# A change to a kernel

A Trainium2 kernel in raw Bass. Each change is traced through the code before it is run; then its result is given, and at the end why.

## The inputs

From the reference program:

~~~python
D_MODEL = 1024
BATCH = 1
SEQ = 1024
DEPTH = 1
DEC_BATCH = 8
DEC_SEQ = 8
PAST_LEN = 8192
PAGE_SIZE = 128
RW_HEAD = 64
RW_HEADS = D_MODEL // 128
RW_DIM = RW_HEADS * RW_HEAD
RW_DECAY_LORA = 64
RW_A_LORA = 64
RW_GATE_LORA = 128
RW_LN_EPS = 64e-5
RW_COLS = 3 * RW_DIM + RW_DECAY_LORA + RW_A_LORA + RW_GATE_LORA
SSM_DIM = D_MODEL
SSM_HEAD = 64
SSM_HEADS = SSM_DIM // SSM_HEAD
SSM_GROUPS = 2
SSM_STATE = 128
SSM_CONV = 4
SSM_CHUNK = 128
SSM_CONV_DIM = SSM_DIM + 2 * SSM_GROUPS * SSM_STATE
SSM_COLS = SSM_DIM + SSM_CONV_DIM + SSM_HEADS
GATE_COLS = 2 * D_MODEL
IN_COLS = RW_COLS + SSM_COLS + GATE_COLS
PEER_HEADS = 8
PEER_NKEYS = 128
PEER_EXPERTS = PEER_NKEYS * PEER_NKEYS
PEER_TOPK = 16
PEER_DKEY = 256
PEER_BLOCK = 128
NORM_EPS = 1e-6
kernel_name = 'rwkv7_mamba2_peer_hybrid_step'
~~~

The reference program's inputs, by name, type and shape:

~~~text
x_prompt: float32 [1, 1024, 1024]
x_sample: float32 [8, 8, 1024]
c_prompt: float32 [1, 1024]
c_sample: float32 [8, 1024]
state_shift: float32 [1, 8, 1024]
state_wkv: float32 [1, 8, 8, 64, 64]
state_conv: float32 [1, 8, 3, 1536]
state_ssm: float32 [1, 8, 16, 64, 128]
w_ada: float32 [1, 1024, 6144]
b_ada: float32 [1, 6144]
norm1_g: float32 [1, 1024]
w_in: float32 [1, 1024, 6416]
rw_mu: float32 [1, 1792]
rw_w0: float32 [1, 512]
rw_w2: float32 [1, 64, 512]
rw_a0: float32 [1, 512]
rw_a2: float32 [1, 64, 512]
rw_g2: float32 [1, 128, 512]
rw_k_k: float32 [1, 512]
rw_k_a: float32 [1, 512]
rw_r_k: float32 [1, 8, 64]
rw_ln_w: float32 [1, 512]
rw_ln_b: float32 [1, 512]
ssm_conv_w: float32 [1, 4, 1536]
ssm_conv_b: float32 [1, 1536]
ssm_dt_bias: float32 [1, 16]
ssm_A_log: float32 [1, 16]
ssm_D: float32 [1, 16]
ssm_norm_w: float32 [1, 1024]
w_pa: float32 [1, 512, 1024]
w_pb: float32 [1, 1024, 1024]
w_out: float32 [1, 1024, 1024]
norm2_g: float32 [1, 1024]
peer_wq: float32 [1, 1024, 2048]
peer_keys: float32 [1, 8, 2, 128, 128]
peer_u: float32 [1, 16384, 1024]
peer_v: float32 [1, 16384, 1024]
final_g: float32 [1024]
w_ada_f: float32 [1024, 2048]
b_ada_f: float32 [2048]
~~~

## The kernel

This version passes the check below. Parts that the changes do not touch are left out, as marked.

~~~python
from contextlib import ExitStack
import numpy as np
import concourse.bass as bass
from concourse import mybir
F32 = mybir.dt.float32
F32R = mybir.dt.float32r
I32 = mybir.dt.int32
U32 = mybir.dt.uint32
ALU = mybir.AluOpType
ACT = mybir.ActivationFunctionType
AX = mybir.AxisListType
P = 128
D = 1024
KC = D // P
SEQ = 1024
NSEQ, DSEQ = 8, 8
T = SEQ + NSEQ * DSEQ
TX = 1 + SEQ + NSEQ * (DSEQ + 1)
TXE = TX + TX % 2
NCOND = 1 + NSEQ
# ... lines 21 to 31 left out
CL = 64
NCH = SEQ // CL
# ... lines 34 to 36 left out
PH, NK, TOPK = 8, 128, 16
# ... lines 38 to 42 left out
for _name, _n in (("b_ada", 64), ("norm1_g", 8), ("norm2_g", 8), ("final_g", 8), ("mu_lora", 2),
                  ("conv_w", 48), ("conv_b", 12), ("ssm_norm_w", 8), ("ln_w", 4), ("ln_b", 4)):
    PCOLS[_name] = slice(_at, _at + _n)
# ... lines 46 to 59 left out
        self.sem, self.steps, self.n, self.lead = sem, list(steps), len(steps), lead
# ... lines 61 to 84 left out
class Core:
    def __init__(self, nc, ctx, io):
        self.nc, self.ctx, self.io, self.sems, self.old = nc, ctx, io, [], []
    def sem(self, name):
        self.sems.append(self.nc.alloc_semaphore(name=name))
        return self.sems[-1]
    def retire(self, *living):
        self.old += [s_ for s_ in self.sems if s_ not in living]
        self.sems = list(living)
    def clear_retired(self):
        self.nc.clear_and_free_semaphores(self.old)
        self.old = []
    def twin(self, name, shape, at=None):
        if at is None:
            at = self.nc.sbuf_base - 4 * int(np.prod(shape[1:]))
# ... lines 100 to 105 stand in the diff
    return k.nc.vector.scalar_tensor_tensor(out=k.mod[:, at:at + 8, :], in0=k.mod[:, at:at + 8, :], scalar=1.0,
                                            in1=bc(k.par[:, PCOLS[g]].unsqueeze(2), [P, 8, NCOND]),
                                            op0=ALU.add, op1=ALU.mult)
def phase_start(k, pj, low_at):
    nc, io = k.nc, k.io
    NSMP = NSEQ * DSEQ
    xh, xl = pj.xh, pj.xl
    with ExitStack() as ctx:
        sb = lambda n, s, dt=F32: ctx.enter_context(nc.sbuf_tensor(n, s, dt))
        cT = k.cT
        ce = sb("ce", [P, KC, NCOND])
        w = [sb(f"ada_w{i}", [P, KC, 512]) for i in range(2)]
        row = [sb(f"ada_row{i}", [NCOND, 512]) for i in range(2)]
# ... lines 119 to 123 left out
        ps = [ctx.enter_context(nc.psum_tensor(f"ada_ps{i}", [P, 512], F32)) for i in range(2)]
# ... lines 125 to 153 left out
        with nc.Block() as block:
            @block.sync
            def _(sp):
# ... lines 157 to 160 left out
                sp.dma_start(cT[:, :, :], io["cT"]).then_inc(s_c, 16)
# ... lines 162 to 174 left out
            def _(act):
                act.wait_ge(s_c, 16)
                nc.scalar.activation(ce[:, :, :], cT[:, :, :], ACT.Exp, scale=-1.0).then_inc(s_exp, 1)
                def row_copy(g):
# ... lines 179 to 181 left out
                    nc.scalar.activation(row[g % 2][:, :], ps[g % 2][0:NCOND, :], ACT.Copy).then_inc(s_row, 1)
# ... lines 183 to 202 left out
                nc.scalar.activation(k.shift_out[:, :, 1:NCOND], xe[:, :, 1 + SEQ + DSEQ:TX:DSEQ + 1], ACT.Copy).then_inc(s_last, 1)
            @block.gpsimd
            def _(pool):
                nc.gpsimd.memset(k.ident[:, :], 0.0).then_inc(s_const, 1)
# ... lines 207 to 212 left out
                nc.gpsimd.affine_select(out=k.ident[:, :], in_=k.ident[:, :], compare_op=ALU.not_equal, fill=1.0,
# ... lines 214 to 229 left out
            def _(pe):
                def group(g):
# ... lines 232 to 234 left out
                    for kc in range(KC):
                        mm = nc.tensor.matmul(ps[g % 2][0:NCOND, :], cT[:, kc, :], w[g % 2][:, kc, :],
                                              start=kc == 0, stop=kc == KC - 1)
                    mm.then_inc(s_mm, 1)
                def turn(g):
# ... lines 240 to 242 left out
                    for m in range(4):
                        mm = nc.tensor.matmul(pst[g % 2][:, m * NCOND:(m + 1) * NCOND], row[g % 2][:, m * P:(m + 1) * P],
                                              k.ident[0:NCOND, 0:NCOND], start=True, stop=True)
# ... lines 246 to 261 left out
            def _(dve):
# ... lines 263 to 268 left out
                v.tensor_tensor(cT[:, :, :], cT[:, :, :], ce[:, :, :], ALU.mult).then_inc(s_silu, 1)
# ... lines 270 to 282 left out
                for g in range(G):
                    dve.wait_ge(s_turn, g + 1)
                    v.tensor_tensor(k.mod[:, 4 * g:4 * g + 4, :], pst[g % 2][:, 0:4 * NCOND].rearrange("p (m c) -> p m c", m=4),
                                    bc(k.par[:, 4 * g:4 * g + 4].unsqueeze(2), [P, 4, NCOND]), ALU.add).then_inc(s_mod, 1)
# ... lines 287 to 289 left out
                def modulate(kc):
# ... lines 291 to 294 left out
                    v.tensor_tensor(smp_in(kc), smp_in(kc), bc(a[:, 1:NCOND].unsqueeze(2), [P, NSEQ, DSEQ]),
                                    ALU.mult).then_inc(*MO.inc("samples_scaled"))
                    dve.wait_ge(MO.sem, MO.done("samples_scaled", kc))
                    v.tensor_tensor(smp(kc)[:, :, 1:1 + DSEQ], smp_in(kc), bc(b[:, 1:NCOND].unsqueeze(2), [P, NSEQ, DSEQ]),
                                    ALU.add).then_inc(*MO.inc("samples"))
                def low(kc):
                    dve.wait_ge(s_h, kc + 1)
                    v.tensor_tensor(xl[:, kc, :], xe[:, kc, :], xh[:, kc, :].bitcast(F32), ALU.subtract).then_inc(s_l, 1)
# ... lines 303 to 312 left out
def token_shift(dve, out, ext, mu, sub_done, wait_sub):
    for o, e in zip(out, ext):
        for ov, (prev, cur) in zip(token_views(o), predecessor_views(e)):
            last = dve.tensor_tensor(ov, prev, cur, ALU.subtract)
    last.then_inc(*sub_done)
    wait_sub()
    for o, e, m in zip(out, ext, mu):
        for ov, (_, cur) in zip(token_views(o), predecessor_views(e)):
# ... lines 321 to 331 left out
class Slices:
    def __init__(self, whole, size):
        self.whole, self.size, self.at = whole, size, 0
    def take(self, rows, *dims):
# ... lines 336 to 342 left out
        return ap.rearrange(f"p ({' '.join(names)}) -> p {' '.join(names)}", **dict(zip(names[:-1], dims[:-1])))
class Projection:
    def __init__(self, k, ctx, xh, xl):
        nc = k.nc
        self.k, self.xh, self.xl = k, xh, xl
        sb = lambda n, s, dt=F32: ctx.enter_context(nc.sbuf_tensor(n, s, dt))
# ... lines 349 to 353 left out
        self.ps = ctx.enter_context(nc.psum_tensor("in_ps", [P, 5, 512], F32))
# ... lines 355 to 370 left out
    def split(self, pool, raw, high, low, count):
# ... lines 372 to 374 left out
        g.tensor_tensor(low[:, :, :], raw[:, :, :], high[:, :, :].bitcast(F32), ALU.subtract).then_inc(self.s_low, 1)
    def products(self, wh, wl, cols, parity, parts, ready=None):
        def at(part):
            a, b = EXT_CHUNKS[part]
            return self.ps[0:cols, 4, 256 * parity:256 * parity + b - a] if part == 2 else self.ps[0:cols, 2 * parity + part, 0:b - a]
        passes = [(w, x, kc) for kc in range(KC) for w, x in ((wh, self.xh), (wh, self.xl), (wl, self.xh))]
        for n, (w, x, kc) in enumerate(passes):
            if ready and n % 3 == 0:
                ready(kc)
            for part in parts:
                a, b = EXT_CHUNKS[part]
                mm = self.k.nc.tensor.matmul(at(part), w[:, kc, :], x[:, kc, a:b], start=n == 0, stop=n == len(passes) - 1)
# ... lines 387 to 396 left out
    def out_of_psum(self, cols, parity):
# ... lines 398 to 401 left out
        rest = self.ps[0:cols, 4, 256 * parity:256 * parity + TX - n]
        return ac.activation(self.out[parity][0:cols, n:TX], rest, ACT.Copy)
# ... lines 404 to 424 left out
        one = pool.alloc_register("in_one")
# ... lines 426 to 441 left out
def phase_inputs(k, pj):
    nc, io = k.nc, k.io
    with ExitStack() as ctx:
        keep = ctx.enter_context(nc.sbuf_tensor("pre_keep", [P, T], F32))
        rp = ctx.enter_context(nc.sbuf_tensor("rwp_rp", [P, NPAIR * 8], F32))
        lw = ctx.enter_context(nc.sbuf_tensor("rwp_lw", [P, NPAIR, 2, P], F32))
        SIZE = 3 * TX + 13 * T
        arena = ctx.enter_context(nc.sbuf_tensor("pre_arena", [P, SIZE], F32))
# ... lines 450 to 452 left out
        new = c_.take(P, NXBC, NCOND, PADP)
# ... lines 454 to 497 left out
        with nc.Block() as block:
# ... lines 499 to 543 left out
            def _(pool):
# ... lines 545 to 556 left out
                k.clear_retired()
# ... lines 558 to 594 left out
            def _(act):
# ... lines 596 to 612 left out
                with act.Fori(0, NXBC // 2) as r:
                    for h in range(2):
# ... lines 615 to 622 left out
                        ac.activation(new[:, bass.ds(m, 1), 1:NCOND, :].rearrange("p a s t -> p (a s) t"), smp[:, :, DSEQ:],
# ... lines 624 to 696 left out
            def _(dve):
# ... lines 698 to 721 left out
                for span, lo, hi in ((SL, 0, SEQ), (DSEQ, SEQ, T)):
                    cs_ = rows[:, 1, lo:hi].rearrange("p (c t) -> p c t", t=span)
                    v.tensor_tensor(rows[:, 2, lo:hi].rearrange("p (c t) -> p c t", t=span),
                                    bc(cs_[:, :, span - 1:span], [SH, (hi - lo) // span, span]), cs_, ALU.subtract).then_inc(s_rows, 1)
# ... lines 726 to 750 left out
                with dve.Fori(0, NPAIR) as r:
# ... lines 752 to 766 left out
                    v.tensor_tensor(lprev, cs, sw, ALU.subtract).then_inc(*DV.inc("csx"))
# ... lines 768 to 784 left out
                    v.tensor_copy(k.lam_end[:, r, 0:NCH], lam[:, CL - 1:SEQ:CL])
                    v.tensor_copy(k.lam_end[:, r, NCH:NCH + NSEQ], lam[:, SEQ + DSEQ - 1:T:DSEQ]).then_inc(*DV.inc("ends"))
# ... lines 787 to 793 left out
def halves():
    return slice(0, 64), slice(64, 128)
def make_masks(k, pool, s):
# ... lines 797 to 808 left out
    for rows in halves():
# ... lines 810 to 827 left out
        for i in range(2):
            stage([lambda: g.tensor_copy(k.ident2[rows, i, :], k.ident[rows, rows])])
# ... lines 830 to 845 left out
class RwChunk:
    def __init__(self, k, ctx, tag, h, other=None):
        sb = lambda n, s: ctx.enter_context(k.nc.sbuf_tensor(f"{tag}_{n}{h}", s, F32))
# ... lines 849 to 855 left out
def rw_matrix_pe(k, b, ch, in5, levels, at):
    nc, PE, AC, DV, h = k.nc, b.PE, b.AC, b.DV, ch.h
    ps = b.ps
# ... lines 859 to 873 left out
        mm = nc.tensor.matmul(four(BANK_M)[rows, p_, :], in5[rows, KA, p_, :], in5[rows, BT, p_, :], start=True, stop=True)
# ... lines 875 to 877 left out
    for q, w in enumerate((BT, KT, VV)):
        for p_, rows in heads:
            mm = nc.tensor.matmul(tok[rows, q, p_, :], in5[rows, w, p_, :], k.ident[rows, rows], start=True, stop=True)
# ... lines 881 to 910 left out
def rw_matrix_dve(k, b, ch, kind, levels, at):
# ... lines 912 to 926 left out
    v.tensor_tensor(xy, unit, tmp, ALU.subtract).then_inc(*DV.inc(f"xy0_{h}"))
# ... lines 928 to 933 left out
    for lv in range(1, levels):
# ... lines 935 to 937 left out
        needed = slice(0 if lv < levels - 1 else CL, 2 * CL)
        part = lambda ap: ap[:, :, needed]
        v.tensor_tensor(part(xy), part(xy), part(pq), ALU.subtract).then_inc(*DV.inc(f"xy{lv}_{h}"))
# ... lines 941 to 947 left out
class RwBuffers:
    def __init__(self, k, ctx, tag, levels, chunks, after_pe, after_act, after_dve, sets=1):
        sb = lambda n, s: ctx.enter_context(k.nc.sbuf_tensor(f"{tag}_{n}", s, F32))
# ... lines 951 to 954 left out
        self.ps = ctx.enter_context(k.nc.psum_tensor(f"{tag}_ps", [P, 8, 512], F32))
# ... lines 956 to 959 left out
class RwSampleBuffers:
    def __init__(self, k, ctx, b, chunk, levels):
        self.chunk, self.ps, self.rhs, self.u = chunk, b.ps, b.rhs, b.u
        after = lambda *steps: [f"{s}_0" for s in steps]
# ... lines 964 to 969 left out
        self.y = ctx.enter_context(k.nc.sbuf_tensor("rws_y", [P, NPAIR, CL], F32))
        self.kr = ctx.enter_context(k.nc.sbuf_tensor("rws_kr", [P, 2 * NPAIR, NSEQ, CL], F32))
class RwSampleInput:
    def __init__(self, k, ctx):
        right = lambda n, s: ctx.enter_context(k.nc.sbuf_tensor(f"rws_{n}", s, F32, side="right"))
        self.k, self.in5, self.S = k, right("in", [P, 5, NPAIR, CL]), right("state", [P, NSEQ, NPAIR, CL])
        self.s_in = k.sem("rws_loaded")
    def load(self, eng):
        io = self.k.io
        eng.dma_start(self.in5[:, :, :, :], io["rwc"][NCH]).then_inc(self.s_in, 16)
        eng.dma_start(self.S[:, :, :, :], io["wkvT"].rearrange("s p a v -> p s a v")).then_inc(self.s_in, 16)
class SsdInput:
    def __init__(self, k, ctx, d, csb0):
        right = lambda n, s: ctx.enter_context(k.nc.sbuf_tensor(f"sp_{n}", s, F32, side="right"))
# ... lines 984 to 989 left out
    def load_x(self, eng, c):
        tok = slice(c * SL, (c + 1) * SL)
        eng.dma_start(self.inx[c % 3][:, :, :], self.k.io["xbc"][:, :, tok].rearrange("a p t -> p a t")).then_inc(self.s_x[c % 3], 16)
    def load_rows(self, eng, c):
        tok, h = slice(c * SL, (c + 1) * SL), c % 2
# ... lines 995 to 998 left out
    def load_d(self, eng):
        for q, part in enumerate(halves()):
            eng.dma_start(self.d[part, :], bc(self.k.io["ssm_D"][q:q + 1, :], [64, KC])).then_inc(self.k.s_d, 16)
def phase_rw_prompt(k, rws, ssd):
    nc, io = k.nc, k.io
    BANK_Y, BANK_S, BANK_MOD = 0, 1, 2
    with ExitStack() as ctx:
        b = RwBuffers(k, ctx, "rwc", LEVELS, (0, 1), [], [], [], sets=2)
        PE, AC, DV = b.PE, b.AC, b.DV
        each = lambda steps: [f"{s}_{h}" for h in range(2) for s in steps]
        PS = Progress(k.sem("rwc_pe_state"), *each(["rhs", "u", "row", "y", "s", "turn"]))
        AS = Progress(k.sem("rwc_act_state"), *each(["u", "row", "y"]))
        DS = Progress(k.sem("rwc_dve_state"), *[f"{s}_{h}" for h in range(2) for s in ("rhs", "s_add", "s", "mod")])
        sb = lambda n, s: ctx.enter_context(nc.sbuf_tensor(f"rwc_{n}", s, F32))
        in5 = [k.first_chunk] + [sb(f"in{i}", [P, 5, NPAIR, CL]) for i in range(1, 4)]
# ... lines 1014 to 1023 stand in the diff
        s_y = [k.sem(f"rwc_y{i}_stored") for i in range(2)]
# ... lines 1025 to 1038 stand in the diff
        bs = RwSampleBuffers(k, ctx, b, b.sets[R % 2][0], levels)
        um = nc.alloc_sbuf_tensor_at("rws_um", [P, 2, NPAIR, NSEQ, CL], dtype=F32, offset=ada_at)
        KR_PIECES = 4
        BANK_YS, SBANK = 2, (0, 1, 3, 4)
        s_out = k.sem("rws_stored")
        wait_of = lambda eng: (lambda S_, step: eng.wait_ge(S_.sem, S_.done(step)))
        def at_of(eng, r):
# ... lines 1046 to 1049 left out
        with nc.Block() as block:
            @block.sync
            def _(sp):
                def load_in(c):
                    sp.dma_start(in5[c % 4][:, :, :, :], io["rwc"][c]).then_inc(s_in[c % 4], 16)
                def load_ada(c):
                    sp.dma_start(wa[c % 2][:, :, :], io["w_ada_rest"][c]).then_inc(s_wa[c % 2], 16)
# ... lines 1057 to 1061 left out
                for c in range(NCH):
# ... lines 1063 to 1065 left out
                    if c == NCH - 6:
                        rws.load(sp)
                    if c == NCH - 4:
# ... lines 1069 to 1072 left out
                    if c == NCH - 2:
                        sp.wait_ge(PS.sem, PS.done("y_0", R - 2))
                        ssd.load_rows(sp, 0)
                    if c + 2 < NCH:
                        sp.wait_ge(PS.sem, PS.done(f"row_{h}", r))
                        load_ada(c + 2)
                    if c + 4 < NCH:
# ... lines 1080 to 1086 left out
                sp.dma_start(io["rw_y"][NCH], bs.y[:, :, :]).then_inc(s_out, 16)
                sp.wait_ge(bs.DV.sem, bs.DV.done("s_0"))
                sp.dma_start(io["wkv_out"][1:NCOND].rearrange("s p a v -> p s a v"), rws.S[:, :, :, :]).then_inc(s_out, 16)
                for h in range(2):
                    sp.wait_ge(s_y[h], 16 * R)
                sp.wait_ge(s_wkv, 16)
                sp.wait_ge(s_out, 32)
                sp.wait_ge(s_rows_copied, 16 * COPY_CHUNK * NCH)
# ... lines 1095 to 1123 stand in the diff
                            since(pe, DS, "s_1", r - 1)
                        else:
                            pe.wait_ge(s_init, 1)
                        for p_, rows in heads:
                            nc.tensor.matmul(four(BANK_U)[rows, p_, :], ch.mt[rows, p_, 128:192], ch.tok[rows, 2, p_, :],
                                             start=True, stop=False)
                            mm = nc.tensor.matmul(four(BANK_U)[rows, p_, :], x[rows, KA, p_, :], S[rows, p_, :],
                                                  start=False, stop=True)
                        mm.then_inc(*PS.inc(f"rhs_{h}"))
                        yield
                        at(DS, f"rhs_{h}")
                        for p_, rows in heads:
# ... lines 1136 to 1143 stand in the diff
                            since(pe, DS, "mod_1", r - 1)
                            if r + 1 < R:
# ... lines 1146 to 1152 stand in the diff
                            pass
                        mm.then_inc(*PS.inc(f"row_{h}"))
                        yield
                        at(AS, f"u_{h}")
                        if h:
                            at(AS, "y_0")
                        else:
# ... lines 1160 to 1164 left out
                            mm = nc.tensor.matmul(o_, ch.tok[rows, 2, p_, :], ch.mt[rows, p_, 192:256], start=False, stop=True)
                        mm.then_inc(*PS.inc(f"y_{h}"))
                        yield
                        for p_, rows in heads:
                            o_ = four(BANK_S)[rows, p_, :]
                            nc.tensor.matmul(o_, ch.tok[rows, 0, p_, :], b.u[rows, p_, :], start=True, stop=False)
                            mm = nc.tensor.matmul(o_, ch.tok[rows, 1, p_, :], ch.tok[rows, 2, p_, :], start=False, stop=True)
# ... lines 1172 to 1178 stand in the diff
                def matrix_part(r, ch):
                    c = 2 * r + ch.h
                    pe.wait_ge(s_in[c % 4], 16 * (c // 4) + 16)
                    if ch.h == 0:
                        since(pe, AS, "y_1", r - 2)
                        since(pe, DS, "mod_1", r - 2)
                        since(pe, AC, f"mx{LEVELS - 1}_1", r - 1)
# ... lines 1186 to 1234 left out
            def _(act):
                def state_part(r):
                    at = at_of(act, r)
                    yield
                    for h in range(2):
# ... lines 1240 to 1249 left out
                        nc.scalar.activation(row[:, :], rowp, ACT.Copy).then_inc(*AS.inc(f"row_{h}"))
# ... lines 1251 to 1272 left out
            def _(dve):
                v = nc.vector
                def state_part(r):
                    at = at_of(dve, r)
                    for h in range(2):
# ... lines 1278 to 1293 left out
                        tiles = slice(c * ADA_STEP + ADA_FIRST, (c + 1) * ADA_STEP + ADA_FIRST)
                        v.tensor_tensor(k.mod[:, tiles, :], modp, bc(k.par[:, tiles].unsqueeze(2), [P, ADA_STEP, NCOND]),
# ... lines 1296 to 1308 left out
                def sample_state_part():
# ... lines 1310 to 1326 left out
                    for p_ in range(NPAIR):
                        last = v.tensor_tensor(St[:, :, p_, :], St[:, :, p_, :],
                                               bc(k.lam_end[:, p_, NCH:NCH + NSEQ].unsqueeze(2), [P, NSEQ, CL]), ALU.mult)
# ... lines 1330 to 1338 left out
def phase_ssd_prompt(k, ssd, smp, ob, d, z):
    nc, io = k.nc, k.io
    with ExitStack() as ctx:
        sb = lambda n, s: ctx.enter_context(nc.sbuf_tensor(f"sp_{n}", s, F32))
        two = lambda n, s: [sb(f"{n}{i}", s) for i in range(2)]
# ... lines 1344 to 1352 left out
        S = sb("state", [P, SH, SD])
        ps = ctx.enter_context(nc.psum_tensor("sp_ps", [P, 8, 512], F32))
# ... lines 1355 to 1365 left out
        tok = lambda c: slice(c * SL, (c + 1) * SL)
        with nc.Block() as block:
# ... lines 1368 to 1382 left out
            def _(pe):
                def front(c):
# ... lines 1385 to 1390 left out
                    for i in range(3):
                        mm = nc.tensor.matmul(cview[:, i, :], rows[h][:, i, :], k.ident[0:SH, 0:SH], start=True, stop=True)
                    mm.then_inc(*PF.inc("col"))
                    for g in range(SG):
                        nc.tensor.matmul(bcv[:, 0, g, :], inx[c % 3][:, 8 + g, :], inx[c % 3][:, 10 + g, :], start=True, stop=True)
                        mm = nc.tensor.transpose(bcv[:, 1, g, :], inx[c % 3][:, 8 + g, :], k.ident[:, :])
                    mm.then_inc(*PF.inc("bc"))
                    for i in range(KC):
                        mm = nc.tensor.transpose(xv[:, 2 * i:2 * i + 2, :].rearrange("p h m -> p (h m)"), inx[c % 3][:, i, :], k.ident[:, :])
# ... lines 1400 to 1444 left out
            def _(dve):
                v = nc.vector
                def front(c):
# ... lines 1448 to 1459 left out
                    for g in range(SG):
                        hh = slice(8 * g, 8 * g + 8)
# ... lines 1462 to 1464 left out
                    for g in range(SG):
                        hh = slice(8 * g, 8 * g + 8)
# ... lines 1467 to 1492 left out
        (_, zp), (_, zs) = predecessor_views(k.io["proj"][Z0 + i])
# ... lines 1494 to 1509 left out
class FirstMergeWeights:
    def __init__(self, k):
        self.k = k
        self.wa, self.wal = k.lasting("mg_wa0", [P, NPAIR, P]), k.twin("mg_wa0_rounded", [P, NPAIR, P])
        self.wb, self.wbl = k.lasting("mg_wb0", [P, KC, P]), k.twin("mg_wb0_rounded", [P, KC, P])
        self.s_w = k.sem("mg_w0_loaded")
    def load(self, eng, m, wa, wb, sem):
        eng.dma_start(wa[:, :, :], self.k.io["w_pa"][m]).then_inc(sem, 16)
# ... lines 1518 to 1524 left out
def phase_ssd_samples_and_post(k, smp, oa, ob, d, z, mw):
# ... lines 1526 to 1528 left out
    with ExitStack() as ctx:
        sb = lambda n, s: ctx.enter_context(nc.sbuf_tensor(f"ss_{n}", s, F32))
        inx, rows, csb = smp.inx, smp.rows, smp.csb
        y, gate, bonus = ([sb(f"{n}{i}", [P, T]) for i in range(2)] for n in ("y", "gate", "bonus"))
        S = sb("state", [P, NSEQ, SH, SD])
# ... lines 1534 to 1545 left out
        ps = ctx.enter_context(nc.psum_tensor("ss_ps", [P, 2, 512], F32))
# ... lines 1547 to 1573 left out
        with nc.Block() as block:
            @block.sync
            def _(sp):
# ... lines 1577 to 1579 left out
                mw.load(sp, 0, mw.wa, mw.wb, mw.s_w)
# ... lines 1581 to 1589 left out
            def _(pool):
                k.clear_retired()
# ... lines 1592 to 1600 left out
            def _(pe):
# ... lines 1602 to 1619 left out
                def heads(lo, hi):
                    for i in range(lo, hi):
                        o_ = yv[64 * (i % 2):64 * (i % 2) + 64, i // 2, :]
                        nc.tensor.matmul(o_, xt[0:L, i, :], w[0:L, i, :], start=True, stop=False)
                        for s in range(NSEQ):
                            t = slice(DSEQ * s, DSEQ * s + DSEQ)
# ... lines 1626 to 1637 left out
                for i in range(3):
                    mm = nc.tensor.matmul(cview[0:L, i, :], rows[:, i, :], k.ident[0:SH, 0:SH], start=True, stop=True)
                mm.then_inc(*PE.inc("col"))
                for g in range(SG):
                    nc.tensor.matmul(bcv[0:L, 0, g, 0:L], inx[:, 8 + g, :], inx[:, 10 + g, :], start=True, stop=True)
                    mm = nc.tensor.transpose(bcv[0:L, 1, g, :], inx[:, 8 + g, :], k.ident[:, :])
                mm.then_inc(*PE.inc("bc"))
                for i in range(KC):
                    mm = nc.tensor.transpose(xv[0:L, 2 * i:2 * i + 2, :].rearrange("p h m -> p (h m)"), inx[:, i, :], k.ident[:, :])
# ... lines 1647 to 1760 left out
            def _(dve):
# ... lines 1762 to 1800 left out
                for i in range(SH):
                    last = v.tensor_scalar(w[0:L, i, :], csb[0:L, i, :], col[0:L, 1, i:i + 1], 0.0, ALU.subtract, ALU.min)
# ... lines 1803 to 1806 left out
                for g in range(SG):
                    hh = slice(8 * g, 8 * g + 8)
# ... lines 1809 to 1812 left out
                for g in range(SG):
                    hh = slice(8 * g, 8 * g + 8)
# ... lines 1815 to 1849 left out
def phase_merge(k, oa, ob, x1, xa, rounded, rstd, mw):
# ... lines 1851 to 1853 left out
    with ExitStack() as ctx:
        sb = lambda n, s, dt=F32: ctx.enter_context(nc.sbuf_tensor(f"mg_{n}", s, dt))
        def both(n, s):
            return sb(n, s), k.twin(f"mg_{n}_rounded", s)
        merged, merged_r = both("merged", [P, KC, T])
        wa, wal = zip((mw.wa, mw.wal), both("wa1", [P, NPAIR, P]))
        wb, wbl = zip((mw.wb, mw.wbl), both("wb1", [P, KC, P]))
        wah = [sb(f"wa_high{i}", [P, NPAIR, P], F32R) for i in range(2)]
        wbh = [sb(f"wb_high{i}", [P, KC, P], F32R) for i in range(2)]
        ga, ga_r = zip(*[both(f"ga{i}", [P, T]) for i in range(2)])
        gb, gb_r = zip(*[both(f"gb{i}", [P, T]) for i in range(2)])
# ... lines 1865 to 1869 left out
        ps = [ctx.enter_context(nc.psum_tensor(f"mg_ps{i}", [P, 3, 512], F32)) for i in range(2)]
# ... lines 1871 to 1896 left out
        with nc.Block() as block:
            @block.sync
            def _(sp):
                def load_out(m):
                    sp.dma_start(wo[m % 4], io["w_out"][m]).then_inc(s_wo[m % 4], 16)
                def load_x(i):
                    part = slice(4 * i, 4 * i + 4)
                    sp.dma_start(x1[:, part, :], io["xT"][:, part, :]).then_inc(s_x[i], 16)
                for m in range(KC):
# ... lines 1906 to 1908 left out
                    if m:
                        mw.load(sp, m, wa[h], wb[h], s_w[h])
# ... lines 1911 to 1932 left out
            def _(pool):
                def low(out, raw, high, number):
                    pool.wait_ge(s_wh, number)
                    nc.gpsimd.tensor_tensor(out, raw, as_f(high), ALU.subtract).then_inc(s_wl, 1)
                for m in range(KC):
                    low(wal[m % 2][:, :, :], wa[m % 2][:, :, :], wah[m % 2][:, :, :], 2 * m + 1)
# ... lines 1939 to 1942 left out
            def _(pe):
# ... lines 1944 to 1951 left out
                for m in range(KC):
# ... lines 1953 to 1958 left out
                    product(pf[0], wah[h][:, :, :], wal[h][:, :, :], xa_r[:, :, :], oa_r[:, :, :], NPAIR,
# ... lines 1960 to 1978 left out
            def _(act):
                copy = lambda out, in_: nc.scalar.activation(out, in_, ACT.Copy)
                def high_a(m):
                    act.wait_ge(s_w[m % 2], 32 * (m // 2 + 1))
                    copy(wah[m % 2][:, :, :], wa[m % 2][:, :, :]).then_inc(s_wh, 1)
# ... lines 1984 to 2027 left out
            def _(dve):
                v = nc.vector
                subtract = lambda out, in0, in1: v.tensor_tensor(out, in0, in1, ALU.subtract)
                for p_ in range(NPAIR):
                    dve.wait_ge(s_oh, p_ + 1)
                    subtract(oa_r[:, p_, :], oa[:, p_, :], as_f(xa_r[:, p_, :])).then_inc(s_ol, 1)
                for kc in range(KC):
                    dve.wait_ge(s_oh, NPAIR + kc + 1)
                    subtract(ob_r[:, kc, :], ob[:, kc, :], as_f(x1_r[:, kc, :])).then_inc(s_ol, 1)
# ... lines 2037 to 2046 left out
                for kc in range(KC):
                    dve.wait_ge(s_mh, kc + 1)
                    subtract(merged_r[:, kc, :], merged[:, kc, :], as_f(ob_r[:, kc, :])).then_inc(s_ml, 1)
# ... lines 2050 to 2054 left out
                def scale(m):
# ... lines 2056 to 2060 left out
                    v.tensor_tensor(smp, smp, bc(a[:, 1:NCOND].unsqueeze(2), [P, NSEQ, DSEQ]), ALU.mult).then_inc(s_a, 1)
# ... lines 2062 to 2072 left out
def add_gated(k, dve, x, y, tmp, gate_at, sem, base):
    v = k.nc.vector
    g = k.mod[:, gate_at, :]
    (xp, xs), (yp, ys), (_, ts) = token_views(x), token_views(y), token_views(tmp)
    if base:
        dve.wait_ge(sem, base)
    v.tensor_tensor(ts, ys, bc(g[:, 1:NCOND].unsqueeze(2), [P, NSEQ, DSEQ]), ALU.mult).then_inc(sem, 1)
# ... lines 2080 to 2083 left out
TG = GTILES * P
TD = T - TG
NTILE = -(-T // P)
LAST = T - (NTILE - 1) * P
NEG = -3.0e38
def phase_scores(k, early, x1, rstd, xg, xd, val, idx):
    nc, io = k.nc, k.io
    NQ = 2 * PH
    with ExitStack() as ctx:
        sb = lambda n, s: ctx.enter_context(nc.sbuf_tensor(f"sc_{n}", s, F32))
# ... lines 2094 to 2114 left out
        parts = (("gathered", xg, slice(0, TG), slice(0, TG)), ("dense", xd, slice(0, DP), slice(TG, SEQ)),
                 ("samples", xd, slice(DP, TD), slice(SEQ, T)))
        DV = Progress(k.sem("sc_dve"), "max1", "idx1", "rep1", "max2", "idx2")
        with nc.Block() as block:
# ... lines 2119 to 2218 left out
            def _(dve):
                v = nc.vector
                tiles = [(j, slice(0, LAST if j == NTILE - 1 else P)) for j in range(NTILE)]
                def split(i):
                    dve.wait_ge(s_wh, i + 1)
                    v.tensor_tensor(wl[i % 2][:, :, :], w[i % 2][:, :, :], wh[i % 2][:, :, :].bitcast(F32), ALU.subtract).then_inc(s_wl, 1)
                def scaled(kc):
# ... lines 2226 to 2229 left out
                    v.tensor_tensor(smp, smp, bc(b[:, 1:NCOND].unsqueeze(2), [P, NSEQ, DSEQ]), ALU.add).then_inc(*NR.inc("samples"))
                def low(kc):
                    b = k.mod[:, SH2 + kc, 0:1]
                    for name, x, to, of in parts:
                        dve.wait_ge(NH.sem, NH.done(name, kc))
                        high = x[0][:, kc, to].bitcast(F32)
                        if name == "samples":
                            op = v.tensor_tensor(x[1][:, kc, to], x1[:, kc, of], high, ALU.subtract)
                        else:
                            op = v.scalar_tensor_tensor(out=x[1][:, kc, to], in0=x1[:, kc, of], scalar=b, in1=high,
                                                        op0=ALU.add, op1=ALU.subtract)
# ... lines 2241 to 2250 left out
                for i in range(NQ):
                    s_, top, rest = sc[i % 2], slice(0, 8), slice(8, 16)
# ... lines 2253 to 2269 left out
                    for j, r in tiles:
                        last = v.max(val[r, j, i, rest], s_[r, j, :])
                    last.then_inc(*DV.inc("max2"))
                    done("max2")
                    for j, r in tiles:
                        last = v.max_index(idx[r, j, i, rest], val[r, j, i, rest], s_[r, j, :])
# ... lines 2276 to 2290 left out
    for n, (w, half, kc) in enumerate(passes):
        yield nc.tensor.matmul(out[:, 0:b - a], w[:, kc, :], half[:, kc, a:b], start=n == 0, stop=n == len(passes) - 1)
class EarlyGroups:
# ... lines 2294 to 2302 left out
    def shared_buffers(self, ctx):
        sb = lambda n, dt=F32: ctx.enter_context(self.k.nc.sbuf_tensor(f"eg_{n}", [P, KC, P], dt))
# ... lines 2305 to 2307 left out
    def buffers(self, ctx, x):
        self.x = x
        sb = lambda n, s, dt=F32: ctx.enter_context(self.k.nc.sbuf_tensor(f"eg_{n}", s, dt))
# ... lines 2311 to 2314 left out
    def more_buffers(self, ctx):
        right = lambda n: ctx.enter_context(self.k.nc.sbuf_tensor(f"eg_{n}", [P, KC, P], F32R, side="right"))
# ... lines 2317 to 2319 left out
    def banks(self, ctx, tag, count=RING):
        ps = [ctx.enter_context(self.k.nc.psum_tensor(f"{tag}_psa{i}", [P, 512], F32)) for i in range(count)]
        self.ps = [ps[i % count] for i in range(self.RING)]
# ... lines 2323 to 2332 left out
    def store(self, sp, g, par):
        sp.wait_ge(self.GE.sem, self.GE.now("all", g))
        row = self.k.io["expert_rows"][g]
        sp.dma_start(row[:, 0:ROW_V], self.out[par % 2][:, 0:ROW_V]).then_inc(self.s_st[par % 2], 16)
        sp.dma_start(row[:, ROW_V + D:ROW], self.out[par % 2][:, ROW_V:TG]).then_inc(self.s_st[par % 2], 16)
# ... lines 2338 to 2356 left out
    def low(self, pool, g, par):
        if self.exists(g):
            pool.wait_ge(self.UH.sem, self.UH.now("all", g))
            self.k.nc.gpsimd.tensor_tensor(self.ul[par][:, :, :], self.u[par % 2][:, :, :], self.uh[par][:, :, :].bitcast(F32),
                                           ALU.subtract).then_inc(*self.UL.inc("all"))
# ... lines 2362 to 2364 left out
        for mm in group_products(self.k.nc, self.ps[par], self.uh[par], self.ul[par], self.x, 0, TG):
# ... lines 2366 to 2369 left out
        for _ in self.products(pe, g, par):
# ... lines 2371 to 2378 left out
def phase_topk(k, early, val, idx, selT, where, gates):
# ... lines 2380 to 2382 left out
    with ExitStack() as ctx:
        sb = lambda n, s, dt=F32: ctx.enter_context(nc.sbuf_tensor(f"tk_{n}", s, dt))
# ... lines 2385 to 2397 left out
        ps = [ctx.enter_context(nc.psum_tensor(f"tk_ps{i}", [P, 512], F32)) for i in range(2)]
# ... lines 2399 to 2407 left out
        def select(v, j, jj, slot, n, DV, done, done_before):
            r = slice(0, n)
# ... lines 2410 to 2442 left out
            v.tensor_tensor(prob[r, :, :], best[r, :, :], bc(best[r, :, 0:1], [n, PH, TOPK]), ALU.subtract).then_inc(*DV.inc("off"))
            done(DV, "abf")
            dense = DV is DD
# ... lines 2446 to 2489 left out
        with nc.Block() as block:
# ... lines 2491 to 2512 left out
            def _(act):
# ... lines 2514 to 2517 left out
                def body(j, jj, slot, n, DV, groups):
# ... lines 2519 to 2525 left out
                    if DV is DD:
# ... lines 2527 to 2533 left out
            def _(pe):
                PE.credit(pe)
                def body(j, jj, slot, n, DV, groups):
                    for g, par, _ in groups:
                        early.group(pe, g, par)
                    if DV is DD:
                        pe.wait_ge(DV.sem, DV.now("gate", jj))
                        pe.wait_ge(AC.sem, AC.before("sel", jj))
                        for i in range(3):
                            mm = nc.tensor.transpose(ps[slot][:, i * P:i * P + n], sel[slot][0:n, i, :], k.ident[0:n, 0:n])
# ... lines 2544 to 2546 left out
            def _(dve):
# ... lines 2548 to 2551 left out
                def body(j, jj, slot, n, DV, groups):
                    def done(S_, step):
                        dve.wait_ge(S_.sem, S_.now(step, j if S_ is EX else jj))
# ... lines 2555 to 2562 left out
def phase_spread(k, early, selT):
# ... lines 2564 to 2571 left out
    with ExitStack() as ctx:
        sb = lambda n, s, dt=F32: ctx.enter_context(nc.sbuf_tensor(f"wt_{n}", s, dt))
# ... lines 2574 to 2579 left out
        ps = ctx.enter_context(nc.psum_tensor("wt_ps", [P, BANKS, BATCH, NK], F32))
# ... lines 2581 to 2603 left out
        def slots(n, lo=0, hi=BATCH):
            at = n * BATCH % RING
            return slice(at + lo, at + hi)
# ... lines 2607 to 2712 left out
def phase_experts(k, first, x, where, gates, acc, acc_tok):
    nc, io = k.nc, k.io
    with ExitStack() as ctx:
        sb = lambda n, s, dt=F32: ctx.enter_context(nc.sbuf_tensor(f"ex_{n}", s, dt))
# ... lines 2717 to 2767 left out
        with nc.Block() as block:
            @block.sync
            def _(sp):
                def load(r, more=True):
# ... lines 2772 to 2783 left out
                    for s in range(2):
# ... lines 2785 to 2787 left out
                        sl = slice(grp, grp + 1) if isinstance(grp, int) else bass.ds(grp, 1)
# ... lines 2789 to 2816 left out
            def _(pe):
# ... lines 2818 to 2826 left out
                def v_job(vg, n):
# ... lines 2828 to 2833 left out
                    ch = slice(n * P, (n + 1) * P)
# ... lines 2835 to 2883 left out
            def _(dve):
                v = nc.vector
                subtract = lambda out, in0, in1: v.tensor_tensor(out, in0, in1, ALU.subtract)
                def u_low(r, s):
                    dve.wait_ge(UH.sem, UH.now(f"u{s}", r))
                    subtract(ul[s][:, :, :], u[s][:, :, :], as_f32(uh[s][:, :, :])).then_inc(*UL.inc(f"u{s}"))
                def v_low(r, par, s):
                    dve.wait_ge(VH.sem, VH.now(f"v{s}", r))
                    subtract(vl[s][par][:, :], vt[s][:, :], as_f32(vh[s][par][:, :])).then_inc(*VL.inc(f"v{s}"))
# ... lines 2893 to 2896 left out
                def w_low(r, par, s):
                    dve.wait_ge(WH.sem, WH.now(f"w{s}", r))
                    subtract(wl[s][par][:, :], w[s][:, :], as_f32(wh[s][par][:, :])).then_inc(*WL.inc(f"w{s}"))
                def add(vg, n):
                    if vg is None:
# ... lines 2902 to 2907 left out
                def slot_weight(r, par, i):
# ... lines 2909 to 2913 left out
                    v.tensor_tensor_reduce(out=rows[i][:, at:at + P], in0=rows[i][:, at:at + P], in1=k.ident[:, :],
# ... lines 2915 to 2975 left out
def phase_final(k, acc, acc_tok):
    nc, io = k.nc, k.io
    with ExitStack() as ctx:
        sb = lambda n, s: ctx.enter_context(nc.sbuf_tensor(f"fin_{n}", s, F32))
# ... lines 2980 to 2994 left out
        with nc.Block() as block:
# ... lines 2996 to 3005 left out
            def _(pe):
                def turn(m):
                    if m >= 2:
                        pe.wait_ge(s_res, 4 * (m - 1))
                    for t in range(GTILES):
                        mm = nc.tensor.transpose(turned[m % 2][:, t * P:(t + 1) * P], acc_tok[:, t, m * P:(m + 1) * P], k.ident[:, :])
# ... lines 3012 to 3037 left out
            def _(dve):
                v = nc.vector
                dense = SEQ - TG
                for m in range(KC):
# ... lines 3042 to 3044 left out
                    v.tensor_tensor(smp(tmp[:, :]), smp(acc[:, m, dense:TD]), bc(gt[:, 1:NCOND].unsqueeze(2), [P, NSEQ, DSEQ]),
# ... lines 3046 to 3056 left out
                def samples(m):
                    a, b = k.mod[:, SCF + m, :], k.mod[:, SHF + m, :]
                    part = smp(y[:, m, SEQ:T])
                    dve.wait_ge(s_n, m + 1)
                    v.tensor_tensor(part, part, bc(a[:, 1:NCOND].unsqueeze(2), [P, NSEQ, DSEQ]), ALU.mult).then_inc(s_ys, 1)
                    dve.wait_ge(s_ys, 2 * m + 1)
                    v.tensor_tensor(part, part, bc(b[:, 1:NCOND].unsqueeze(2), [P, NSEQ, DSEQ]), ALU.add).then_inc(s_ys, 1)
# ... lines 3064 to 3068 left out
def program(nc, io):
    with ExitStack() as ctx:
        k = Core(nc, ctx, io)
        for name, shape in (("proj", (PROJ_TILES + 1, P, TX)), ("rwc", (NCH + 1, P, 5, NPAIR, CL)),
                            ("rw_gate", (NPAIR, P, T)), ("rw_bonus", (NPAIR, P, T)), ("rw_y", (NCH + 1, P, NPAIR, CL)),
# ... lines 3074 to 3076 left out
        k.copied = NK - COPY_CHUNK * NCH
        k.par = k.lasting("par", [P, NPAR])
        k.mod = k.lasting("mod", [P, 64, NCOND])
        k.ident = k.lasting("ident", [P, P])
# ... lines 3081 to 3084 left out
        with ExitStack() as until_merge:
# ... lines 3086 to 3101 left out
            with nc.sbuf_tensor("xe_high", [P, KC, TXE], F32R) as xh, nc.sbuf_tensor("xe_low", [P, KC, TXE], F32R) as xl, \
# ... lines 3103 to 3121 left out
            with nc.sbuf_tensor("ssd_z", [P, KC, T], F32) as z:
# ... lines 3123 to 3129 left out
            with nc.sbuf_tensor("mg_oa_high", [P, NPAIR, T], F32, side="right") as xa:
# ... lines 3131 to 3133 left out
        with ExitStack() as mixer:
# ... lines 3135 to 3143 left out
            with nc.sbuf_tensor("x_gathered_high", [P, KC, TG], F32R) as xgh, \
                    nc.sbuf_tensor("x_gathered_low", [P, KC, TG], F32R) as xgl:
                xg = [xgh, xgl]
                with nc.sbuf_tensor("selT", [P, 3, TD], F32) as selT:
                    early.buffers(early_ctx, xg)
                    with nc.sbuf_tensor("val", [P, NTILE, 2 * PH, TOPK], F32) as val, \
                            nc.sbuf_tensor("idx", [P, NTILE, 2 * PH, TOPK], U32) as idx:
# ... lines 3151 to 3167 left out
def _arrays(x):
# ... lines 3169 to 3174 left out
    wa = np.concatenate([f("w_ada")[0], f("w_ada_f")], axis=1)
# ... lines 3176 to 3238 left out
~~~

## The check

Each version is built for the chip and then run in the instruction-level simulator with its race detector on. The run must end, and the outputs must be finite and agree with the reference within bounds. A version can fail by a data race, a semaphore race, a deadlock, NaN or inf, wrong values, a read of memory that it has not written, or a refusal by the build. The simulator fills memory that was never written with NaN and refuses most reads of bytes that still belong to an earlier tile.

## Change 1, to the kernel above

~~~diff
--- before.py
+++ after.py
@@ -100,6 +100,8 @@
         return self.nc.alloc_sbuf_tensor_at(name, shape, dtype=F32R, offset=at)
     def lasting(self, name, shape, dt=F32):
         return self.ctx.enter_context(self.nc.sbuf_tensor(name, shape, dt))
+COL_TILE = 32
+COL_TILES = P // COL_TILE
 ADA_FIRST = 16
 ADA_STEP = (64 - ADA_FIRST) // NCH
 def scale_gain(k, at, g):
@@ -1014,10 +1016,9 @@
         S = sb("state", [P, NPAIR, CL])
         y = [sb(f"y{i}", [P, NPAIR, CL]) for i in range(2)]
         ada_at = nc.sbuf_base
-        wa, wal = zip(*[(sb(f"ada{i}", [P, KC, ADA_STEP * P]), k.twin(f"rwc_ada_low{i}", [P, KC, ADA_STEP * P])) for i in range(2)])
-        wah = [ctx.enter_context(nc.sbuf_tensor(f"rwc_ada_high{i}", [P, KC, ADA_STEP * P], F32R)) for i in range(2)]
-        cond = ctx.enter_context(nc.sbuf_tensor("rwc_cond", [P, KC, 2 * NCOND], F32R))
-        fold = sb("fold", [2 * NCOND, NCOND])
+        wa = [sb(f"ada{i}", [P, KC, ADA_STEP * P]) for i in range(2)]
+        cond = sb("cond", [P, KC, COL_TILE])
+        fold = sb("fold", [P, COL_TILE])
         s_in = [k.s_first_chunk] + [k.sem(f"rwc_in{i}_loaded") for i in range(1, 4)]
         s_wa = [k.sem(f"rwc_ada{i}_loaded") for i in range(2)]
         s_mod = k.sem("rwc_gains_scaled")
@@ -1025,14 +1026,12 @@
         s_wkv = k.sem("rwc_state_stored")
         s_rows_copied = k.sem("rwc_v_rows_copied")
         s_init = k.sem("rwc_state_zeroed")
-        s_cond = k.sem("rwc_cond_split")
-        s_ah = k.sem("rwc_ada_high_made")
-        s_al = k.sem("rwc_ada_low_made")
+        s_cond = k.sem("rwc_cond_padded")
         heads = [(p_, rows) for p_ in range(NPAIR) for rows in halves()]
         four = lambda bank: b.ps[:, bank, 0:256].rearrange("p (a t) -> p a t", a=4)
         ACOLS = ADA_STEP * P
-        row = sb("ada_row", [2 * NCOND, ACOLS])
-        rowp = b.ps[0:2 * NCOND, BANK_MOD, 0:ACOLS]
+        row = sb("ada_row", [P, ACOLS])
+        rowp = b.ps[:, BANK_MOD, 0:ACOLS]
         modp = b.ps[:, BANK_MOD, ACOLS:ACOLS + ADA_STEP * NCOND].rearrange("p (m c) -> p m c", m=ADA_STEP)
         R = NCH // 2
         levels = DSEQ.bit_length() - 1
@@ -1095,29 +1094,24 @@
             @block.gpsimd
             def _(pool):
                 g = nc.gpsimd
+                g.memset(cond[:, :, :], 0.0).then_inc(s_cond, 1)
+                pool.wait_ge(s_cond, 1)
                 g.tensor_copy(cond[:, :, 0:NCOND], k.cT[:, :, :]).then_inc(s_cond, 1)
-                g.tensor_tensor(fold[:, :], k.ident[0:2 * NCOND, 0:NCOND], k.ident[0:2 * NCOND, NCOND:2 * NCOND], ALU.add).then_inc(s_cond, 1)
-                pool.wait_ge(s_cond, 2)
-                g.tensor_tensor(cond[:, :, NCOND:2 * NCOND], k.cT[:, :, :], cond[:, :, 0:NCOND].bitcast(F32), ALU.subtract).then_inc(s_cond, 1)
-                for c in range(NCH):
-                    pool.wait_ge(s_wa[c % 2], 16 * (c // 2) + 16)
-                    for kc in range(KC):
-                        g.tensor_copy(wah[c % 2][:, kc, :], wa[c % 2][:, kc, :]).then_inc(s_ah, 1)
-                    for kc in range(KC):
-                        pool.wait_ge(s_ah, KC * c + kc + 1)
-                        g.tensor_tensor(wal[c % 2][:, kc, :], wa[c % 2][:, kc, :], wah[c % 2][:, kc, :].bitcast(F32),
-                                        ALU.subtract).then_inc(s_al, 1)
-                    if c == 1:
-                        k.clear_retired()
+                for q in range(COL_TILES):
+                    part = slice(COL_TILE * q, COL_TILE * q + COL_TILE)
+                    pool.wait_ge(s_cond, 2 + q)
+                    g.tensor_copy(fold[part, :], k.ident[part, part]).then_inc(s_cond, 1)
+                pool.wait_ge(s_cond, 2 + COL_TILES)
+                k.clear_retired()
             @block.tensor
             def _(pe):
                 def state_part(r):
                     at = at_of(pe, r)
                     for h, ch in enumerate(b.sets[r % 2]):
                         x = in5[(2 * r + h) % 4]
-                        rest = (nc.tensor.matmul(rowp, cond[:, kc, :], part[:, kc, :], start=kc == 0 and part is wah[h],
-                                                 stop=kc == KC - 1 and part is wal[h])
-                                for kc in range(KC) for part in (wah[h], wal[h]))
+                        rest = (nc.tensor.matmul(rowp[COL_TILE * q:COL_TILE * q + COL_TILE, :], cond[:, j + q, :], wa[h][:, j + q, :],
+                                                 start=j == 0, stop=j == KC - COL_TILES)
+                                for j in range(0, KC, COL_TILES) for q in range(COL_TILES))
                         if h:
                             at(DS, "s_0")
                         elif r:
@@ -1136,8 +1130,8 @@
                             mm = nc.tensor.matmul(four(BANK_U)[rows, p_, :], ch.xy[rows, p_, 1, :], b.rhs[rows, p_, :],
                                                   start=True, stop=True)
                         mm.then_inc(*PS.inc(f"u_{h}"))
-                        pe.wait_ge(s_al, KC * (2 * r + h + 1))
-                        pe.wait_ge(s_cond, 3)
+                        pe.wait_ge(s_wa[h], 16 * r + 16)
+                        pe.wait_ge(s_cond, 2 + COL_TILES)
                         if h:
                             at(DS, "mod_0")
                         else:
@@ -1146,7 +1140,7 @@
                                 since(pe, DV, "t0_1", r + 1)
                             else:
                                 pe.wait_ge(bs.DV.sem, bs.DV.done("t0_0"))
-                        for _ in range(KC):
+                        for _ in range(COL_TILES):
                             next(rest)
                         yield
                         for mm in rest:
@@ -1172,7 +1166,7 @@
                         mm.then_inc(*PS.inc(f"s_{h}"))
                         at(AS, f"row_{h}")
                         for m in range(ADA_STEP):
-                            mm = nc.tensor.matmul(modp[:, m, :], row[:, m * P:(m + 1) * P], fold[:, :],
+                            mm = nc.tensor.matmul(modp[:, m, :], row[:, m * P:(m + 1) * P], fold[:, 0:NCOND],
                                                   start=True, stop=True)
                         mm.then_inc(*PS.inc(f"turn_{h}"))
                         yield
~~~

### Trace

1. The hunks in diff order.
   - Module level: adds `COL_TILE = 32` and `COL_TILES = 4`.
   - Buffers: `wal` and `wah` go. `wa[0..1]` stay `[P, 8, 384]` F32. `cond` becomes F32 `[P, 8, 32]` and `fold` becomes `[P, 32]`.
   - Semaphores: `s_ah` and `s_al` go; `s_cond` is renamed.
   - `row` becomes `[P, 384]`, and `rowp` takes all 128 partitions of bank 2, columns 0 to 383. `modp` stays at columns 384 to 410.
   - Pool body: memset, copy into `cond`, four copies into `fold`, then `k.clear_retired()`.
   - PE `rest`: 16 F32R matmuls become 8 F32 matmuls over four column tiles.
   - PE waits: `s_al` becomes `s_wa[h]`, and `s_cond` 3 becomes 6.
   - `next(rest)` runs 4 times instead of 8.
   - The turn matmul reads `fold[:, 0:NCOND]`.

2. Sizes. `NCH` = 16, so `ADA_STEP` = 48 // 16 = 3 and `ACOLS` = 384. `modp` ends at 384 + 27 = 411, below 512 fp32, so one bank holds both. `NCOND` = 9 fits in 32 columns. SBUF loses two `wah` of 12288 bytes each. `cond` grows from 576 to 1024 bytes and `fold` from 36 to 128. Net space shrinks.

3. Do the removed `wal` names leave their bytes used by something else? `twin` places its tensor at `nc.sbuf_base` minus its own size, which is exactly the bytes of the `wa` just allocated. So `wal` was `wa` rewritten in place, and PE already read those bytes up to `row_h`. `um` sits at `ada_at` with 2·4·8·64·4 = 16384 bytes, inside the two `wa` (24576 bytes), as before. `cond`, `fold` and `row` begin at `ada_at` + 24576, clear of `um`. The wait guarding `um` is in left-out lines, but the last PE reader of those bytes still signals `row_1`, so the hazard it must cover is unchanged.

4. Pool counts on `s_cond`. The memset gives 1; `wait_ge(s_cond, 1)`; the copy gives 2. Copy q=0 waits 2 and gives 3, q=1 waits 3 and gives 4, q=2 waits 4 and gives 5, q=3 waits 5 and gives 6. Pool then waits 2 + 4 = 6, and PE waits 6. Every instruction is held until the earlier one completes, so the WAW on `cond` between memset and copy is closed, and each value has one meaning.
   The Trainium skill's GPSIMD page warns that Pool program order does not order cores; a wait stands at each dependency here. All operands are SBUF F32, with starts 0, 32, 64 and 96 equal on both sides.

5. Contents. `fold[32q+i, c] = ident[32q+i, 32q+c]`, which is 1 only where i = c. `cond` columns 9 to 31 are zero, so PSUM rows 32q+9 to 32q+31 become finite zeros. All `ident` bytes were set in the first phase, and `k.cT` was already read here by Pool.

6. PE accumulation, h=0, r=0. j=0: q=0..3 uses `kc` 0,1,2,3 into partitions 0, 32, 64, 96, all with `start=True`. j=4: q=0..3 uses `kc` 4..7 with `start=False`, `stop=True` (KC − COL_TILES = 4). Every `kc` occurs once. The final sum over q is made by `fold`.
   Question: does the start of q=1 erase the partial of q=0 in the same bank? The PSUM page of the Trainium skill puts the zero region at bank × the 32-partition quadrants written. Each tile has M=32, exactly one quadrant, so the four groups are independent.

7. Are the operands legal? Stationary `cond[:, kc, :]` is `[128, 32]`, moving `wa[h][:, kc, :]` is `[128, 384]`, and both are F32. The output is 384 fp32 at start partition 0, 32, 64 or 96, which that skill lists as the column-tile positions. `rowp[32q:32q+32, :]` slices the 128-row view properly. All tiles share one row tile (K=128), so the hazard of different row tiles in one bank does not arise.

8. The generator is lazy and reads `h`. It is created and exhausted in the same trip of `for h, ch in enumerate(...)`, and `h` is local to `state_part`, so matrix parts interleaved at `yield` cannot change it. Four `next` calls take j=0; `for mm in rest` takes the four of j=4. `mm` is then the last one, and `row_h` is attached to it. The TensorE page says MATMULs complete in program order, so the increment covers all eight.

9. The removed Pool chain carried the wait for the weight DMA. The new wait is `pe.wait_ge(s_wa[h], 16 * r + 16)`, before the first `next(rest)`. Chunk c = 2r+h is load number r on `s_wa[h]`: r=0 needs 16, r=3 needs 64, r=7 needs 128. SP issues `load_ada(c + 2)` only after `PS.done(f"row_{h}", r)`, so one load per semaphore is in flight and PE has finished the old bytes. No two loads can mix their increments. Deadlock? Load r+1 needs `row_h` of r, which needs load r only; Pool is no longer in that cycle.

10. Bank 2 now has `rowp` in quadrants 1 to 3 too. Could another user collide there? Before the first matmul, h=0 takes `since(pe, DS, "mod_1", r - 1)` and `t0_1` of r+1 (or the sample `t0_0`), while h=1 takes `at(DS, "mod_0")`. `modp` already spanned all quadrants and the head matrices use both partition halves, so those waits are bank-wide. After `row_h`, ACT copies `rowp` to `row`; PE reaches the turn only after `at(AS, f"row_{h}")`. The turn's `start=True` clears bits only when the row sums are finished. The interleaved matrix code is partly left out; old partials in quadrant 0 already lived across the same yield.

11. Row copy and turn. ACT's `activation(row[:, :], rowp, ACT.Copy)` now has 128 partitions on both sides, all written by the four tiles. The turn has K=128, M=128, N=9 and writes `modp[:, m, :]`. No stale or NaN row enters the sum.

12. `k.clear_retired()` moves from after chunk 1 to the start of the block. Could a retired semaphore still be in use? `s_first_chunk` is used past chunk 1 in this phase, so it had to be living already. `phase_ssd_samples_and_post` clears as the first Pool instruction of its block, which shows that this design clears right after a phase boundary. The `retire` call preceding this phase is in left-out lines, so some uncertainty stays.

13. Precision. Both operands are now plain F32 instead of a high/low split of the weights and conditions, so the product is no coarser. Wrong values have no visible source.

14. Weighing. No printed line gives a fault. The riskiest new access is PE reading `wa[h]` directly, closed by `pe.wait_ge(s_wa[h], 16 * r + 16)` with SP's `row_h` wait; next is four open groups in bank 2, closed by the per-quadrant zero region. The earlier semaphore clear is the remaining doubt. The forecast is a pass.

Verdict before the run: it passes the check (chance of passing: 86 in 100).

### Result

The version passed the check. It also gave the right result on a Trainium2 chip.

## Why change 1 passed

A near version failed with a data race:

~~~text
RaceCondition: Serialization hazard (Pool instruction with Q7 core 2 reading SBUF partitions 32-47 then Pool instruction with Q7 core 0 reading SBUF partitions 32-47): the earlier instruction is Pool instruction #310 and engine Pool is only synchronized with Pool instructions through #309 when the current instruction issues; two Q7 cores both reading, or both writing, the same 16 SBUF partitions at the same time can corrupt data and hang the Pool engine (seen on trn2 hardware). Make the Pool engine wait for the earlier instruction's completion before it issues the current one.
Earlier instruction:
[cut]
~~~

From that version to this one:

~~~diff
--- before.py
+++ after.py
@@ -1100,4 +1100,5 @@
                 for q in range(COL_TILES):
                     part = slice(COL_TILE * q, COL_TILE * q + COL_TILE)
+                    pool.wait_ge(s_cond, 2 + q)
                     g.tensor_copy(fold[part, :], k.ident[part, part]).then_inc(s_cond, 1)
                 pool.wait_ge(s_cond, 2 + COL_TILES)
~~~

The easiest place to break is the Pool engine's run of small copies into `fold`. The rule comes from the message: two Q7 cores may not read, or write, the same 16 partitions at the same time, and the message has the Pool engine wait for the earlier instruction's completion before it issues the current one. The cores are counted from an operand's start partition.

The copy `g.tensor_copy(cond[:, :, 0:NCOND], k.cT[:, :, :])` starts at partition 0, so core 2 reads partitions 32-47. The q=1 copy reads `k.ident[part, part]` from partition 32, so core 0 reads 32-47. They share no data, yet they meet on those partitions.

In this version `pool.wait_ge(s_cond, 2 + q)` makes q=0 wait for 2, which is the completed `cond` copy, and q=1 wait for 3. The near version lacks only that line. Its Pool engine was synchronized through #309, likely the memset covered by `pool.wait_ge(s_cond, 1)`, and #310 is likely the `cond` copy; the message is cut before it names the pair.

On PE, the four open groups in one bank stay apart because each writes one 32-partition quadrant, the zero region that the Trainium skill's PSUM page gives. `pe.wait_ge(s_wa[h], 16 * r + 16)` replaces the weight wait lost with the Pool chain.

The trace in hindsight. The forecast was right. Step 4 decided it: its recount of `s_cond` (1, 2, then 3 to 6) shows each Pool instruction held until the earlier one completes. Its reason is narrower than the hazard. It says that "a wait stands at each dependency here", but no data dependency joins the `cond` copy to the q=1 copy, or one `fold` copy to the next. The wait for 2 covers the `cond` copy, which together with a later `fold` copy would put two cores on the same partitions. Between two `fold` copies no 16 partitions are shared, since each covers its own 32, so the waits for 3 to 5 are not needed against this hazard. It listed starts 0, 32, 64 and 96 without counting the cores from them. The other numbers hold on recount, among them 576 and 1024 bytes, 16384 inside 24576, and 128 at r=7. Steps 3, 10 and 12 rested partly on left-out lines; the pass settles for this build the doubt about the earlier `k.clear_retired()`.

To carry over. When a change adds consecutive Pool instructions whose operands start at different partitions, count the Q7 cores from each start and check for a completion wait wherever two cores reach the same 16 partitions, even if both only read and no data passes between them.
